# Router logits rebuilt as four column-tiled partial products plus a selection matmul, with the routing scratch buffers moved

A Trainium2 kernel in raw Bass, reviewed for correctness before it was run.

## The reference

~~~python
import jax, jax.numpy as jnp
from jax import lax
import numpy as np
D_MODEL = 1024
BATCH = 1
SEQ = 256
DEPTH = 1
DEC_BATCH = 1
DEC_SEQ = 1024
PAST_LEN = 512
GRID_W = 64
HEAD_DIM = 128
N_HEADS = D_MODEL // HEAD_DIM
N_KV_HEADS = N_HEADS // 4
Q_BLOCK = 128
ROPE_THETA = 10000.0
ATTN_W = N_HEADS * HEAD_DIM
KV_W = N_KV_HEADS * HEAD_DIM
POOL_WINDOWS = (2, 4, 8, 16)
POOL_GROUPS = len(POOL_WINDOWS)
POOL_W = D_MODEL // 2
POOL_GC = POOL_W // POOL_GROUPS
IN_W = ATTN_W + 2 * KV_W + POOL_W + 2 * D_MODEL
N_EXP_GROUPS = 4
EXP_PER_GROUP = 4
N_EXPERTS = N_EXP_GROUPS * EXP_PER_GROUP
TOP_K = 2
D_EXPERT = 256
EPS = 1e-6
kernel_name = "hybrid_diffusion_prefix_gqa_pool_hiermoe_step"
def rms_norm(x, g):
    xf = x.astype(jnp.float32)
    y = xf * lax.rsqrt(jnp.mean(xf * xf, axis=-1, keepdims=True) + EPS)
    return (y * g.astype(jnp.float32)).astype(x.dtype)
def axial_rope_tables(n_tokens):
    rows = n_tokens // GRID_W
    t = jnp.arange(rows * GRID_W)
    row = (t // GRID_W).astype(jnp.float32)
    col = (t % GRID_W).astype(jnp.float32)
    nf = HEAD_DIM // 4
    freq = ROPE_THETA ** (-jnp.arange(nf, dtype=jnp.float32) / nf)
    ang = jnp.concatenate([row[:, None] * freq, col[:, None] * freq], axis=-1)
    return jnp.cos(ang), jnp.sin(ang)
def apply_axial_rope(x, cos, sin):
    xf = x.astype(jnp.float32)
    half = HEAD_DIM // 2
    nf = half // 2
    c = cos[None, :, None, :]
    s = sin[None, :, None, :]
    def rot(xh, ch, sh):
        x1, x2 = xh[..., :nf], xh[..., nf:]
        return jnp.concatenate([x1 * ch - x2 * sh, x2 * ch + x1 * sh], axis=-1)
    xr = rot(xf[..., :half], c[..., :nf], s[..., :nf])
    xc = rot(xf[..., half:], c[..., nf:], s[..., nf:])
    return jnp.concatenate([xr, xc], axis=-1).astype(x.dtype)
def block_attention(q, k, v):
    b, lq = q.shape[0], q.shape[1]
    nb = lq // Q_BLOCK
    grp = N_HEADS // N_KV_HEADS
    qb = q.reshape(b, nb, Q_BLOCK, N_KV_HEADS, grp, HEAD_DIM).transpose(1, 0, 2, 3, 4, 5)
    scale = HEAD_DIM ** -0.5
    def one_block(qi):
        s = jnp.einsum('bqkgd,bskd->bkgqs', qi, k).astype(jnp.float32) * scale
        p = jax.nn.softmax(s, axis=-1).astype(v.dtype)
        return jnp.einsum('bkgqs,bskd->bqkgd', p, v)
    o = lax.map(one_block, qb)
    return o.transpose(1, 0, 2, 3, 4, 5).reshape(b, lq, ATTN_W)
def multiscale_pool(xp, w_pool, pool_scale):
    b, l, _ = xp.shape
    xf = xp.astype(jnp.float32)
    cs = jnp.concatenate([jnp.zeros((b, 1, POOL_W), jnp.float32), jnp.cumsum(xf, axis=1)], axis=1)
    t = jnp.arange(l)
    outs = []
    for gi, w in enumerate(POOL_WINDOWS):
        lo = jnp.clip(t - w // 2, 0, l)
        hi = jnp.clip(t + w // 2, 0, l)
        sl = slice(gi * POOL_GC, (gi + 1) * POOL_GC)
        csg = cs[:, :, sl]
        s = jnp.take(csg, hi, axis=1) - jnp.take(csg, lo, axis=1)
        cnt = (hi - lo).astype(jnp.float32)[None, :, None]
        outs.append(s / cnt - xf[:, :, sl])
    d = jnp.stack(outs, axis=2).astype(xp.dtype)
    y = jnp.einsum('blgc,gce->blge', d, w_pool).reshape(b, l, POOL_W)
    return y * pool_scale
def hierarchical_moe(h, w_rg, w_re, w_g, w_u, w_d):
    b, l, d = h.shape
    x = h.reshape(b * l, d)
    xf = x.astype(jnp.float32)
    g_logits = xf @ w_rg.astype(jnp.float32)
    p_group = jax.nn.softmax(g_logits, axis=-1)
    g_sel = jnp.argmax(g_logits, axis=-1)
    p_sel = jnp.take_along_axis(p_group, g_sel[:, None], axis=-1)
    e_logits = (xf @ w_re.astype(jnp.float32)).reshape(-1, N_EXP_GROUPS, EXP_PER_GROUP)
    e_in = jnp.take_along_axis(e_logits, g_sel[:, None, None], axis=1)[:, 0]
    top_v, top_i = lax.top_k(e_in, TOP_K)
    w_top = jax.nn.softmax(top_v, axis=-1) * p_sel
    eid = g_sel[:, None] * EXP_PER_GROUP + top_i
    gate = jnp.sum(jax.nn.one_hot(eid, N_EXPERTS, dtype=jnp.float32) * w_top[..., None], axis=1)
    hid = jax.nn.silu(jnp.einsum('td,edf->tef', x, w_g)) * jnp.einsum('td,edf->tef', x, w_u)
    hid = hid * gate[:, :, None].astype(hid.dtype)
    y = jnp.einsum('tef,efd->td', hid, w_d)
    return y.reshape(b, l, d)
def trunk_layer(x, cvec, rope, ctx_kv, lp):
    b, l, _ = x.shape
    mod = jnp.einsum('bd,de->be', jax.nn.silu(cvec), lp['w_ada']) + lp['b_ada']
    sh1, sc1, gt1, sh2, sc2, gt2 = jnp.split(mod[:, None, :], 6, axis=-1)
    h = rms_norm(x, lp['norm1_g']) * (1 + sc1) + sh1
    proj = h @ lp['w_in']
    cuts = [ATTN_W, ATTN_W + KV_W, ATTN_W + 2 * KV_W, ATTN_W + 2 * KV_W + POOL_W,
            ATTN_W + 2 * KV_W + POOL_W + D_MODEL]
    q, k, v, xp, ga, gb = jnp.split(proj, cuts, axis=-1)
    q = rms_norm(q.reshape(b, l, N_HEADS, HEAD_DIM), lp['q_norm_g'])
    k = rms_norm(k.reshape(b, l, N_KV_HEADS, HEAD_DIM), lp['k_norm_g'])
    v = v.reshape(b, l, N_KV_HEADS, HEAD_DIM)
    k_ctx_out, v_ctx_out = k, v
    if rope is not None:
        q = apply_axial_rope(q, rope[0], rope[1])
        k = apply_axial_rope(k, rope[0], rope[1])
    if ctx_kv is not None:
        k_all = jnp.concatenate([ctx_kv[0].astype(k.dtype), k], axis=1)
        v_all = jnp.concatenate([ctx_kv[1].astype(v.dtype), v], axis=1)
    else:
        k_all, v_all = k, v
    attn = block_attention(q, k_all, v_all)
    pool = multiscale_pool(xp, lp['w_pool'], lp['pool_scale'])
    merged = jax.nn.sigmoid(ga) * (attn @ lp['w_branch_a']) + jax.nn.sigmoid(gb) * (pool @ lp['w_branch_b'])
    x = x + gt1 * (merged @ lp['w_out'])
    h2 = rms_norm(x, lp['norm2_g']) * (1 + sc2) + sh2
    x = x + gt2 * hierarchical_moe(h2, lp['w_router_group'], lp['w_router_expert'],
                                   lp['w_exp_gate'], lp['w_exp_up'], lp['w_exp_down'])
    return x, k_ctx_out, v_ctx_out
def setup_inputs(seed: int = 0) -> dict:
    key = jax.random.key(seed)
    ks = jax.random.split(key, 26)
    f32 = jnp.float32
    nrm = lambda k, shape, s: jax.random.normal(k, shape, f32) * s
    return {
        'x_prompt': nrm(ks[0], (BATCH, SEQ, D_MODEL), 1.0),
        'x_sample': nrm(ks[1], (DEC_BATCH, DEC_SEQ, D_MODEL), 1.0),
        'cache_k': nrm(ks[2], (DEC_BATCH, DEPTH, PAST_LEN, N_KV_HEADS, HEAD_DIM), 1.0),
        'cache_v': nrm(ks[3], (DEC_BATCH, DEPTH, PAST_LEN, N_KV_HEADS, HEAD_DIM), 1.0),
        'c': nrm(ks[4], (DEC_BATCH, D_MODEL), 1.0),
        'c_ctx': nrm(ks[5], (D_MODEL,), 1.0),
        'norm1_g': 1.0 + nrm(ks[6], (DEPTH, D_MODEL), 0.02),
        'norm2_g': 1.0 + nrm(ks[7], (DEPTH, D_MODEL), 0.02),
        'w_ada': nrm(ks[8], (DEPTH, D_MODEL, 6 * D_MODEL), 0.5 * D_MODEL ** -0.5),
        'b_ada': nrm(ks[9], (DEPTH, 6 * D_MODEL), 0.02),
        'w_in': nrm(ks[10], (DEPTH, D_MODEL, IN_W), D_MODEL ** -0.5),
        'q_norm_g': 1.0 + nrm(ks[11], (DEPTH, HEAD_DIM), 0.02),
        'k_norm_g': 1.0 + nrm(ks[12], (DEPTH, HEAD_DIM), 0.02),
        'w_pool': nrm(ks[13], (DEPTH, POOL_GROUPS, POOL_GC, POOL_GC), POOL_GC ** -0.5),
        'pool_scale': 1.0 + nrm(ks[14], (DEPTH, POOL_W), 0.02),
        'w_branch_a': nrm(ks[15], (DEPTH, ATTN_W, D_MODEL), ATTN_W ** -0.5),
        'w_branch_b': nrm(ks[16], (DEPTH, POOL_W, D_MODEL), POOL_W ** -0.5),
        'w_out': nrm(ks[17], (DEPTH, D_MODEL, D_MODEL), D_MODEL ** -0.5),
        'w_router_group': nrm(ks[18], (DEPTH, D_MODEL, N_EXP_GROUPS), D_MODEL ** -0.5),
        'w_router_expert': nrm(ks[19], (DEPTH, D_MODEL, N_EXPERTS), D_MODEL ** -0.5),
        'w_exp_gate': nrm(ks[20], (DEPTH, N_EXPERTS, D_MODEL, D_EXPERT), D_MODEL ** -0.5),
        'w_exp_up': nrm(ks[21], (DEPTH, N_EXPERTS, D_MODEL, D_EXPERT), D_MODEL ** -0.5),
        'w_exp_down': nrm(ks[22], (DEPTH, N_EXPERTS, D_EXPERT, D_MODEL), D_EXPERT ** -0.5),
        'final_norm_g': 1.0 + nrm(ks[23], (D_MODEL,), 0.02),
    }
def reference(x_prompt, x_sample, cache_k, cache_v, c, c_ctx, norm1_g, norm2_g, w_ada, b_ada, w_in,
              q_norm_g, k_norm_g, w_pool, pool_scale, w_branch_a, w_branch_b, w_out,
              w_router_group, w_router_expert, w_exp_gate, w_exp_up, w_exp_down, final_norm_g):
    rope = axial_rope_tables(x_sample.shape[1])
    cvec_ctx = jnp.broadcast_to(c_ctx[None, :], (x_prompt.shape[0], D_MODEL))
    xp, xs = x_prompt, x_sample
    new_k, new_v = [], []
    for i in range(DEPTH):
        lp = {
            'norm1_g': norm1_g[i], 'norm2_g': norm2_g[i], 'w_ada': w_ada[i], 'b_ada': b_ada[i],
            'w_in': w_in[i], 'q_norm_g': q_norm_g[i], 'k_norm_g': k_norm_g[i],
            'w_pool': w_pool[i], 'pool_scale': pool_scale[i], 'w_branch_a': w_branch_a[i],
            'w_branch_b': w_branch_b[i], 'w_out': w_out[i], 'w_router_group': w_router_group[i],
            'w_router_expert': w_router_expert[i], 'w_exp_gate': w_exp_gate[i],
            'w_exp_up': w_exp_up[i], 'w_exp_down': w_exp_down[i],
        }
        xp, kc, vc = trunk_layer(xp, cvec_ctx, None, None, lp)
        new_k.append(kc)
        new_v.append(vc)
        xs, _, _ = trunk_layer(xs, c, rope, (cache_k[:, i], cache_v[:, i]), lp)
    y_prompt = rms_norm(xp, final_norm_g)
    y_sample = rms_norm(xs, final_norm_g)
    new_cache_k = jnp.stack(new_k, axis=1)
    new_cache_v = jnp.stack(new_v, axis=1)
    return (y_prompt, y_sample, new_cache_k, new_cache_v)
_drawn_inputs = setup_inputs
def setup_inputs(seed=0):
    import zlib
    import numpy as np
    out = dict(_drawn_inputs(seed))
    spreads = {}
    factors = {'cache_k': 8.0,
     'cache_v': 8.0,
     'norm1_g': 2.887,
     'norm2_g': 5.567,
     'q_norm_g': 8.0,
     'k_norm_g': 3.092,
     'pool_scale': 8.0,
     'final_norm_g': 2.902}
    for name, (base, spread) in spreads.items():
        noise = np.random.default_rng([zlib.crc32(name.encode()), seed]).standard_normal(out[name].shape)
        drawn = base * np.exp(spread * noise) if base else spread * noise
        out[name] = __import__('jax').numpy.asarray(drawn.astype(out[name].dtype))
    for name, factor in factors.items():
        out[name] = (out[name] * factor).astype(out[name].dtype)
    return out
~~~

## The kernel before

This version passed the check below.

Parts that the change does not touch are left out, as marked.

~~~python
from collections import namedtuple
from contextlib import ExitStack
import numpy as np
import concourse.bass as bass
from concourse import mybir
ALU = mybir.AluOpType
ACT = mybir.ActivationFunctionType
AX = mybir.AxisListType
F32 = mybir.dt.float32
F32R = mybir.dt.float32r
I32 = mybir.dt.int32
P = 128
D = 1024
CTX, LAT, PAST = 256, 1024, 512
TOK = CTX + LAT
TILES = TOK // P
CTX_TILES = CTX // P
KC = D // P
HEADS, KV, HD = 8, 2, 128
GRP = HEADS // KV
KEYS = TOK + PAST
KEY_TILES = KEYS // P
LAT_KEYS = LAT + PAST
EG, EPG, NE, FE = 4, 4, 16, 256
NR = EG + NE
EPS = 1e-6
GRID_W, THETA = 64, 10000.0
PAIR = 2 * P
QUAD = 32
N_ADA = 6 * D // PAIR
GROUPS = [(0, 512), (512, 512), (1024, 256)]
STREAMS = [(0, CTX), (CTX, LAT)]
PADW = 8
XPW = 4 * PADW + TOK
XSEG = [(PADW, 0, CTX), (3 * PADW + CTX, CTX, LAT)]
HALF = TILES // 2
HOME, T = 2, 108
FILLS = -(-TOK // T)
HOMES = HOME * NE
WHOLE = float(3 << 22)
SPARE = max(min(k * -(-(TOK - HOME * T) // T), (2 * TOK - (HOME * T - T + 1) * k) // T) for k in range(1, NE + 1))
SLOTS = HOMES + SPARE
# ... lines 43 to 55 left out
def build(nc, io, last_block=99):
    with ExitStack() as ctx:
# ... lines 58 to 61 left out
        passed = nc.alloc_semaphore("passed")
        def sem(name):
            early.append(nc.alloc_semaphore(name))
            return early[-1]
        KB = 1024
        RA, RHL, RKV, RW, RS, RC = 0, 40 * KB, 120 * KB, 176 * KB, 200 * KB, 205 * KB
        psum = ctx.enter_context(nc.psum_tensor("psum", [P, 4096], F32))
# ... lines 69 to 151 left out
        XP_PAIRS, GATE_PAIRS, Q_PAIRS = 2, 7, 4
        G0, Q0, K0, V0, L0 = 2, 9, 13, 14, 15
        N_PAIRS = 16
# ... lines 155 to 157 left out
        AUX = (3072, 3584)
        ROWS_AT = AUX[0]
        SCALE = HD ** -0.5
        SHORTS = 4
        SHORT_PV = 1024
        def turned_at(z, c):
            return par_sets[z == 0] + 512 * c
        FIRST = (0, 4, 1, 5, 2, 6, 3, 7)
        X_BUFS = 3
# ... lines 167 to 172 left out
        with nc.Block() as block:
            @block.sync
            def _(sp):
                sp.dma_start(cc[:], io["cvec"]).then_inc(s["c_in"], 16)
                for t in range(TILES):
                    sp.dma_start(xt[:, t, :], io["x"][t]).then_inc(x_in[t], 16)
                    if t == 0:
                        sp.dma_start(ident[:], io["ident"]).then_inc(s["consts"], 16)
                    if t == 1:
                        sp.dma_start(vecs[:], io["vecs"]).then_inc(s["consts"], 16)
                for i, b in enumerate(FIRST):
                    if i >= 6:
# ... lines 185 to 228 left out
                for c in range(4):
                    sp.wait_ge(s["py_out"], 3 * (c + 1))
                    sp.dma_start(io["poolT"][c], sq[c % 2][:]).then_inc(s["py_st"], 16)
                    sp.wait_ge(s["py_st"], 16 * (c + 1))
                    if c == 0:
# ... lines 234 to 258 left out
            def _(pe):
                def turn_x(t):
                    pe.wait_ge(s["x_scaled"], t + 1)
                    if t == 0:
                        pe.wait_ge(s["consts"], 32)
                    if t >= X_BUFS:
                        pe.wait_ge(s["xT_outa"], t - X_BUFS + 1)
# ... lines 266 to 355 left out
                def pooled(c):
                    for q, (g, w) in enumerate(GROUPS):
# ... lines 358 to 360 left out
                        pe.matmul(psum[:, AUX[n % 2]:AUX[n % 2] + w], wpool[:, c, :], dpool[:, c, g:g + w],
                                  start=True, stop=True).then_inc(s["py_ps"], 1)
                project(Q0, 0, hooks={2 * c: lambda c=c: pooled(c) for c in range(4)})
                pe.wait_ge(s["py_out"], 12)
# ... lines 365 to 442 left out
            def _(act):
# ... lines 444 to 506 left out
                def square(n, j):
# ... lines 508 to 510 left out
                    else:
                        act.wait_ge(s["ss_mm"], 2 * n + 1)
                    nc.scalar.activation(sq[j][:], psum[:, par_sets[j]:par_sets[j] + TOK], ACT.Square).then_inc(s[f"sq_r{j}"], 1)
                def sums_out(n, j):
                    act.wait_ge(s["ss_mm"], 2 * n + j + 1)
# ... lines 516 to 552 left out
                def short_exp(z):
                    act.wait_ge(s["s_neg_max"], z + 1)
                    act.wait_ge(s["s_turned"], 2 * z)
                    for g in range(GRP):
                        nc.scalar.activation(sprob[:, g, :], psum[:, AUX[0] + CTX * g:AUX[0] + CTX * (g + 1)], ACT.Exp,
                                             bias=short_nmax[:, g:g + 1], scale=q_tab[:, z % 2, z // 2, 0, g:g + 1], accum_out=short_sum[:, g:g + 1]).then_inc(s["s_exped"], 1)
                def short_turned(z):
                    act.wait_ge(s["s_turned"], 2 * z + 1)
# ... lines 561 to 644 left out
            def _(dve):
# ... lines 646 to 659 left out
                nc.vector.tensor_copy(csq[:], cs[:].rearrange("p k q -> p q k")).then_inc(s["csq_r"], 1)
                dve.wait_ge(s["consts"], 32)
                own.step(nc.vector.reduce_sum(sel[:], ident[:].rearrange("p (j r) -> p r j", r=QUAD), AX.X))
                dve.sem_inc(s["c_silu"], 1)
# ... lines 664 to 828 left out
                def short_low(z):
                    dve.wait_ge(s["s_scored"], z + 1)
                    dve.wait_ge(s["s_exped"], GRP * z)
                    own.step(nc.vector.reduce_max(short_max_[:], psum[:, AUX[0]:AUX[0] + GRP * CTX].rearrange("p (g k) -> p g k", k=CTX), AX.X))
                    nc.vector.tensor_tensor(short_nmax[:], short_max_[:], q_tab[:, z % 2, z // 2, 1, :], ALU.mult).then_inc(s["s_neg_max"], 1)
                def short_norm(z):
                    dve.wait_ge(s["s_exped"], GRP * (z + 1))
# ... lines 836 to 866 left out
        pool_lo = at("pool_lo", [P, 4, TOK], F32R, RKV + 20 * KB)
        pool_raw = [at(f"pool_raw{k}", [P, TOK], F32, o) for k, o in enumerate((RS, RW + 16 * KB, RHL + 10 * KB, RHL + 15 * KB))]
        mrow = [at(f"mrow{m}", [P, P], F32, RKV + 52 * KB + 512 * m) for m in range(2)]
        wb_hi = [at(f"wb_hi{q}", [P, 4, P], F32R, RW + 4 * q * KB) for q in range(4)]
        wb_raw = [at(f"wb_raw{q}", [P, 4, P], F32, RW + (4 * q + 2) * KB) for q in range(4)]
        wb_lo = [at(f"wb_lo{q}", [P, 4, P], F32R, RW + (4 * q + 2) * KB) for q in range(4)]
        A_AT = (RW + 16 * KB, RW + 8 * KB)
# ... lines 874 to 876 left out
        merged = at("merged", [P, KC, TOK], F32, RA)
        wo_hi = [at(f"wo_hi{k}", [P, D], F32R, RKV + 4 * k * KB) for k in range(KC)]
        WO_AT = [RKV + (32 + 4 * k) * KB for k in range(6)] + [RW, RW + 4 * KB]
        wo_raw = [at(f"wo_raw{k}", [P, D], F32, WO_AT[k]) for k in range(KC)]
        wo_lo = [at(f"wo_lo{k}", [P, D], F32R, WO_AT[k]) for k in range(KC)]
        mh = [at(f"mh{j}", [P, KC, P], F32R, A_AT[j]) for j in range(2)]
        ml = [at(f"ml{j}", [P, KC, P], F32R, A_AT[j] + 4 * KB) for j in range(2)]
        x1 = at("x1", [P, TILES, D], F32, RHL)
        gt1_row, m2_row, sh2_row = ([at(f"{n}{q}", [P, KC, P], F32, RHL + (o + 4 * q) * KB) for q in range(2)]
                                    for n, o in (("gt1_row", 40), ("m2_row", 48), ("sh2_row", 56)))
        h2 = [at(f"h2_{j}", [P, D], F32, RHL + (64 + 4 * j) * KB) for j in range(2)]
        gt2_row = [at(f"gt2_row{q}", [P, KC, P], F32, RA + (16 + 4 * q) * KB) for q in range(2)]
        x1T = at("x1T", [P, KC, P], F32, RHL + 72 * KB)
        route = at("route", [P, ROUTE_W], F32, RHL + 76 * KB)
        w_route = at("w_route", [P, KC, NR], F32, RHL + 79 * KB + 256)
        w_scaled = at("w_scaled", [P, 2, KC, NR], F32, RS)
        before_r = at("before_r", [P, P], F32R, RS + 1280)
        ones_r = at("ones_r", [P, P], F32R, RS + 1792)
        shift_logit = at("shift_logit", [P, 2, NR], F32, RS + 2304)
        logits = at("logits", [P, TILES, NR], F32, RS + 2560)
        for n in ("b_hi b_lo a_hi a_lo wo_hi wo_lo at_hi at_lo pl_hi pl_lo rows_ps rows_r rows_st mmB mmA b_out a_out a_in0 a_in1 ga_in merged last "
                  "mh ml mmO o_gated o_x1 sq rt turned x1T logit cst_ps consts wr w_scaled casts h2 h2_st0 h2_st1").split():
            s["m_" + n] = sem("b3_" + n)
        b_in = [sem(f"b3_b_in{q}") for q in range(4)]
        landed = [sem(f"b3_landed{t}") for t in range(TILES)]
        GB_IN, WO_IN = 16, 32
        X_IN = [48] * KC + [16] * (TILES - KC)
        Y_IN = [n + 16 for n in X_IN]
        loaded = [sem(f"b3_loaded{k}") for k in range(6)]
        row_in = {(n, q): loaded[2 * i + q] for i, n in enumerate(("m2", "sh2", "gt1")) for q in range(2)}
        POOL_IN = 16
        ROW_IN = {"m2": 32, "sh2": 32, "gt1": 16}
        ROW_AT = {"gt1": 2 * KC, "sh2": 3 * KC, "gt2": 5 * KC, "m2": 6 * KC}
        def row_of(name, q):
            a = 2 * ROW_AT[name]
            return io["rows"][a:a + 2 * KC, :].rearrange("(c q) n -> q c n", q=2)[q:q + 1].broadcast_to([P, KC, P])
        prob = [at(f"prob{j}", [P, GRP, LAT_KEYS], F32, RHL + 24 * j * KB) for j in range(2)]
        pT_hi = [[at(f"pT_hi{b}_{j}", [P, GRP * P], F32R, RHL + (48 + 8 * b + 4 * j) * KB) for j in range(2)] for b in range(3)]
        pT_lo = [[at(f"pT_lo{b}_{j}", [P, GRP * P], F32R, RHL + (50 + 8 * b + 4 * j) * KB) for j in range(2)] for b in range(3)]
        q_hi = [at(f"q_hi{j}", [P, GRP, P], F32R, RHL + (72 + 4 * j) * KB) for j in range(2)]
        q_lo = [at(f"q_lo{j}", [P, GRP, P], F32R, RHL + (74 + 4 * j) * KB) for j in range(2)]
        v_hi = at("v_hi", [P, KEY_TILES, KV * HD], F32R, RKV + 42 * KB)
        v_lo = at("v_lo", [P, KEY_TILES, KV * HD], F32R, RKV + 28 * KB)
        inv_row = at("inv_row", [P, GRP, P], F32, RW + 21 * KB)
        TP, PV, SPREAD = 2048, 3584, 1536
# ... lines 922 to 926 left out
        def latent(u, kv):
            qt = u - 8 * kv
            return Unit(u, kv, (qt + CTX_TILES) * P, None, LAT_KEYS, CTX)
        def rows_of_q(x):
            return q_tab[:, bass.ds(x.u - 8 * x.kv + CTX_TILES, 1), x.kv, :, :].rearrange("p t c g -> p (t c) g")
        units = [latent(u, u // 8)._replace(par=u % 2) for u in range(16)]
        def uses(x, g):
# ... lines 934 to 954 left out
        def first_unit(x):
            return isinstance(x.u, int) and x.u == 0
        def scores_at(x, g):
            return g % 2 * (2048 if first_unit(x) else 512)
        def keys_at(g, b):
            return 512 * ((b + 2) % 3 if g % 2 else b)
        def split_rows(kv, g):
            return slice(None), slice(CTX_TILES + 3 * g, CTX_TILES + 3 * g + 3), slice(kv * HD, (kv + 1) * HD)
        r_at = [RKV + 32 * KB]
        def routed(name, shape, dt=F32):
            r_at[0] += (4 * int(np.prod(shape[1:])) + 31) // 32 * 32
            return at(name, shape, dt, r_at[0] - (4 * int(np.prod(shape[1:])) + 31) // 32 * 32)
        EARLY = TILES - 3
        PARTS = [(0, EARLY), (EARLY, TILES)]
        e_at = [RA + 32 * KB]
        def early_routed(name, shape, dt=F32):
            e_at[0] += (4 * int(np.prod(shape[1:])) + 31) // 32 * 32
            return at(name, shape, dt, e_at[0] - (4 * int(np.prod(shape[1:])) + 31) // 32 * 32)
        gmax, psel, v1, v2, wexp = (early_routed(n, [P, TILES]) for n in ("gmax", "psel", "v1", "v2", "wexp"))
        rsub, geq, gsel = (early_routed(n, [P, TILES, EG]) for n in ("rsub", "geq", "gsel"))
        e_in, eeq, rest = (early_routed(n, [P, TILES, EPG]) for n in ("e_in", "eeq", "rest"))
        pick = [early_routed(f"pick{c}", [P, TILES, EPG]) for c in range(2)]
        picks = early_routed("picks", [P, TILES, EPG])
        by_expert = early_routed("by_expert", [P, TILES, EG, EPG])
        either = early_routed("either", [P, TILES, NE], F32R)
        row = early_routed("row", [P, TILES, NE])
        chosen_tok = early_routed("chosen_tok", [P, 2, TILES, NE])
        rsum = early_routed("rsum", [P, TILES])
        pos = early_routed("pos", [P, 2, TILES])
        hotT = early_routed("hotT", [P, 2, TILES, HOMES], F32R)
        assert e_at[0] <= RHL
        hot_e = [at(f"hot_e{c}", [P, EARLY, T], F32R, RHL + (40 + 8 * c) * KB) for c in range(2)]
        full = at("full", [P, TILES, NE], F32, RHL + 51 * KB)
        by_pick = at("by_pick", [P, 2, TILES, NE], F32, RS + 3424)
        hot_l = routed("hot_l", [P, 2, TILES - EARLY, T], F32R)
        count = routed("count", [P, NE])
        fills = routed("fills", [P, NE, FILLS])
        starts = routed("starts", [P, NE])
        sums = routed("sums", [P, NE, NE])
        past = routed("past", [P, SPARE, NE])
        owner = routed("owner", [P, SPARE])
        first = routed("first", [P, 2, TILES])
        posA, posB = (routed(n, [P, 2 * TILES]) for n in ("posA", "posB"))
        above = routed("above", [P, 2, TILES, HOMES])
        hotB = routed("hotB", [P, 2 * TILES, T], F32R)
        hotW = routed("hotW", [P, 2 * TILES, 2, HOMES], F32R)
        above_s = at("above_s", [P, 2 * TILES, SPARE], F32, RA)
        hotT_s = at("hotT_s", [P, 2 * TILES, SPARE], F32R, RA + 3 * KB)
        hotW_s = at("hotW_s", [P, 2 * TILES, 2, SPARE], F32R, RA + 6 * KB)
# ... lines 1004 to 1007 left out
        assert r_at[0] <= RC
        k_at = [RHL + 56 * KB]
        def kept(name, shape, dt):
            k_at[0] += (4 * int(np.prod(shape[1:])) + 31) // 32 * 32
            return at(name, shape, dt, k_at[0] - (4 * int(np.prod(shape[1:])) + 31) // 32 * 32)
        ids = kept("ids", [P, SLOTS], I32)
        wrow = kept("wrow", [P, SPARE], I32)
# ... lines 1015 to 1020 left out
        n_tiles, ends = (kept(n, [P, NE], F32) for n in ("n_tiles", "ends"))
        assert k_at[0] <= RHL + 60 * KB
        o = 0
        tabs = {}
# ... lines 1025 to 1035 left out
        xg = [at(f"xg{j}", [P, D], F32, RA + (32 + 4 * j) * KB) for j in range(2)]
        xT = [at(f"xT{q}", [P, KC, 4 * T], F32R, (RW + 8 * KB, RHL + 60 * KB)[q]) for q in range(2)]
        yst = [at(f"yst{j}", [P, D], F32, RHL + (40 + 4 * j) * KB) for j in range(2)]
        yst_last = at("yst_last", [P, D], F32, RA + 36 * KB)
        gu_x, gu_s = ([at(f"{n}{c}", [P, 2, 2 * T], F32, RHL + o * KB + 1728 * c) for c in range(2)] for n, o in (("gu_x", 74), ("gu_s", 48)))
        sig, hid = ([at(f"{n}{c}", [P, 2 * T], F32, RHL + o * KB + 896 * c) for c in range(2)] for n, o in (("sig", 52), ("hid", 54)))
        hid_hi = [at(f"hid_hi{q}", [P, 2, 2 * T], F32R, (RS + 2 * KB, RHL + 78 * KB)[q]) for q in range(2)]
        hid_lo = [at(f"hid_lo{q}", [P, 2, 2 * T], F32R, (RW + 22 * KB, RS)[q]) for q in range(2)]
        x_s = at("x_s", [P, KC, T], F32, RW + 8 * KB)
        sig_s, hid_s = (at(n, [P, 2, P], F32, RHL + o * KB) for n, o in (("sig_s", 48), ("hid_s", 49)))
# ... lines 1046 to 1050 left out
        XT_PS, GU_PS, HT_PS, Y_PS = 2048, ((0, 512), (1024, 1536)), 1024, 3072
# ... lines 1052 to 1083 left out
        LG, SHIFT, COUNTS, IDS, WEIGHTS = 3072, 3584, 512, 3840, 1536
        RANKS = (3584, 0)
        IDS_S = 1024
        TURN = 2048
# ... lines 1088 to 1092 left out
        BY_PE = (0, 1, 2, 3, 4, 6, 8)
        BY_DVE = [t for t in range(TILES) if t not in BY_PE]
# ... lines 1095 to 1100 left out
        with nc.Block() as block:
            @block.sync
            def _(sp):
# ... lines 1104 to 1143 left out
                def store_h2(t):
                    sp.wait_ge(s["m_h2"], t + 1)
                    sp.dma_start(io["h2d"][t * P:(t + 1) * P, :], h2[t % 2][:]).then_inc(s[f"m_h2_st{t % 2}"], 16)
                load_gb(0)
                load_gb(1)
# ... lines 1149 to 1181 left out
                load_row("gt1", gt1_row, 1)
                sp.dma_start(w_route[:], io["w_route"]).then_inc(s["m_wr"], 16)
                load_row("m2", m2_row, 0)
                load_row("sh2", sh2_row, 0)
# ... lines 1186 to 1319 left out
            def _(pe):
                def head(x, g):
# ... lines 1322 to 1332 left out
                    for b in range(3):
# ... lines 1334 to 1340 left out
                        pe.matmul(o, qh[:, g, :], kT_lo[:, x.kv, k], start=False, stop=False)
                        pe.matmul(o, ql[:, g, :], kT_hi[:, x.kv, k], start=False, stop=True).then_inc(s["a_scored"], 1)
                def values(x, c):
                    b, g = c % 3, c // 3
# ... lines 1345 to 1399 left out
                def product(o, w_h, w_l, a_hi, a_lo, depth, sem_, ready=lambda k: None):
                    for k in range(depth):
                        ready(k)
                        for a, b in ((w_h, a_hi), (w_h, a_lo), (w_l, a_hi)):
                            for g, w in GROUPS:
                                mm = pe.matmul(psum[:, o + g:o + g + w], a[:, k, :], b[:, k, g:g + w],
                                               start=(k == 0 and a is w_h and b is a_hi), stop=(k == depth - 1 and a is w_l))
                    mm.then_inc(sem_, 1)
                pe.wait_ge(s["a_exped"], 4 * 16)
                pe.wait_ge(s["a_row"], 17)
                pe.transpose(psum[0:12 * KC, LG:LG + P], mods[:].rearrange("p c q -> p (c q)"), ident[:])
                pe.transpose(psum[0:2 * KC, LG + P:LG + 2 * P], m2[:].rearrange("p c q -> p (c q)"), ident[:]).then_inc(s["m_rows_ps"], 1)
                def pool_ready(k):
                    pe.wait_ge(s["m_pl_hi"], k + 1)
# ... lines 1414 to 1421 left out
                pe.wait_ge(s["m_at_lo"], KC)
                for c in range(KC):
                    pe.wait_ge(s["m_a_hi"], c + 1)
                    pe.wait_ge(s["m_a_lo"], c + 1)
                    if c < 2:
                        pe.wait_ge(s["m_b_out"], KC - 1 + c)
                    else:
                        pe.wait_ge(s["m_a_out"], c - 1)
                    product(par_sets[c % 2], wa_hi[c % 2], wa_lo[c % 2], h_hi, h_lo, KC, s["m_mmA"])
                def turn(t):
                    pe.wait_ge(s["m_o_x1"], t + 1)
                    pe.wait_ge(s["m_x1T"], t)
                    for k in range(KC):
                        mm = pe.transpose(psum[:, TURN + k * P:TURN + (k + 1) * P], x1[:, t, k * P:(k + 1) * P], ident[:])
                    mm.then_inc(s["m_turned"], 1)
                def logit(t):
                    pe.wait_ge(s["m_x1T"], t + 1)
                    if t >= EARLY:
                        pe.wait_ge(s["r_mask"], 1)
                    pe.wait_ge(s["m_w_scaled"], 2)
                    for k in range(KC):
                        mm = pe.matmul(psum[:, LG + t * NR:LG + (t + 1) * NR], x1T[:, k, :], w_scaled[:, int(t >= CTX_TILES), k, :],
                                       start=(k == 0), stop=(k == KC - 1))
                    mm.then_inc(s["m_logit"], 1)
                def shift():
                    pe.wait_ge(s["m_wr"], 16)
                    for q in range(2):
                        for k in range(KC):
                            mm = pe.matmul(psum[:, SHIFT + q * NR:SHIFT + (q + 1) * NR], mods[:, 3 * KC + k, q:q + 1].broadcast_to([P, P]), w_route[:, k, :],
                                           start=(k == 0), stop=(k == KC - 1))
                    mm.then_inc(s["m_cst_ps"], 1)
                masks = either[:].rearrange("p t e -> p (t e)")
                def early_ranks():
                    pe.wait_ge(s["r_mask"], 2)
                    pe.wait_ge(s["m_casts"], 2)
                    n = EARLY * NE
                    pe.matmul(psum[:, RANKS[0]:RANKS[0] + n], before_r[:], masks[:, 0:n], start=True, stop=False)
                    for d in range(1, EARLY):
                        mm = pe.matmul(psum[:, RANKS[0] + d * NE:RANKS[0] + n], ones_r[:], masks[:, 0:n - d * NE], start=False, stop=(d == EARLY - 1))
                    mm.then_inc(s["r_ranks"], 1)
                def early_totals():
                    pe.wait_ge(s["m_o_gated"], TILES - 1)
                    n = TILES - EARLY
                    for t in range(EARLY):
                        pe.matmul(psum[:, RANKS[1]:RANKS[1] + n * NE].rearrange("p (t e) -> p t e", e=NE), ones_r[:],
                                  either[:, t:t + 1, :].broadcast_to([P, n, NE]), start=(t == 0), stop=False)
                def token_ids(hot, c, t, first=False, last=False):
# ... lines 1469 to 1474 left out
                def out(t):
                    j = t % 2
                    o = 1024 * j
                    if t == 1:
                        pe.wait_ge(s["m_last"], len(GROUPS))
                    elif t >= 2:
                        pe.wait_ge(s["m_o_gated"], t - 1)
# ... lines 1482 to 1486 left out
                        pe.wait_ge(s["m_wo_lo"], KC)
                    for k in range(KC):
                        if t == TILES - 1 and k == 2:
                            early_ranks()
                        if t == 0 and k == KC - 1:
                            pe.wait_ge(s["m_mh"], 2)
                        for w in (wo_hi, wo_lo):
                            for h in range(2):
                                pe.matmul(psum[:, o + 512 * h:o + 512 * (h + 1)], mh[j][:, k, :], w[k][:, 512 * h:512 * (h + 1)],
                                          start=(k == 0 and w is wo_hi), stop=False)
                        if t and k == 4:
                            turn(t - 1)
                    pe.wait_ge(s["m_ml"], t + 2)
                    for k in range(KC):
                        if t and k == 4:
                            logit(t - 1)
                        for h in range(2):
                            mm = pe.matmul(psum[:, o + 512 * h:o + 512 * (h + 1)], ml[j][:, k, :], wo_hi[k][:, 512 * h:512 * (h + 1)],
                                           start=False, stop=(k == KC - 1))
                    mm.then_inc(s["m_mmO"], 1)
                    if t == 1:
                        shift()
                for t in range(TILES):
                    out(t)
                early_totals()
                early_ids()
                turn(TILES - 1)
                logit(TILES - 1)
                pe.wait_ge(s["r_mask"], 3)
                late = masks[:, EARLY * NE:]
                n = (TILES - EARLY) * NE
                pe.matmul(psum[:, RANKS[1]:RANKS[1] + n], before_r[:], late, start=False, stop=False)
                for d in range(1, TILES - EARLY):
                    mm = pe.matmul(psum[:, RANKS[1] + d * NE:RANKS[1] + n], ones_r[:], late[:, 0:n - d * NE], start=False, stop=(d == TILES - EARLY - 1))
                mm.then_inc(s["r_ranks"], 1)
                pe.matmul(psum[:, COUNTS:COUNTS + TILES * NE], ones_r[:], masks, start=True, stop=True).then_inc(s["r_ranks"], 1)
                for c in range(2):
                    pe.wait_ge(s["r_onehot"], 2 + c)
                    for t in range(EARLY, TILES):
                        mm = token_ids(hot_l[:, c, t - EARLY, :], c, t, last=(c == 1 and t == TILES - 1))
                mm.then_inc(s["r_ids_ps"], 1)
                def slot_weights(c):
                    pe.wait_ge(s["r_onehot"], 4)
# ... lines 1530 to 1535 left out
                def turn(e, r):
# ... lines 1537 to 1545 left out
                    for k in range(KC):
                        mm = pe.transpose(dst[:, k // 4, k % 4, :], xg[r][0:T, k * P:(k + 1) * P], ident[0:T, 0:T])
                    mm.then_inc(s["e_turned"], 1)
                def gate_up(e, q, c):
# ... lines 1550 to 1655 left out
            def _(act):
# ... lines 1657 to 1714 left out
                act.wait_ge(s["m_rows_ps"], 1)
                nc.scalar.copy(mrow[0][0:12 * KC, :], psum[0:12 * KC, LG:LG + P]).then_inc(s["m_rows_r"], 1)
                nc.scalar.copy(mrow[1][0:2 * KC, :], psum[0:2 * KC, LG + P:LG + 2 * P]).then_inc(s["m_rows_r"], 1)
                def b_high(n):
                    act.wait_ge(b_in[n % 4], 16 * (n // 4 + 1))
# ... lines 1720 to 1737 left out
                def high(t, ks=slice(0, KC)):
                    nc.scalar.copy(mh[t % 2][:, ks, :], merged[:, ks, t * P:(t + 1) * P]).then_inc(s["m_mh"], 1)
                act.wait_ge(s["m_mmA"], KC - 1)
                act.wait_ge(s["m_merged"], KC - 1)
                high(0, slice(0, KC - 1))
                act.wait_ge(s["m_last"], 1)
                high(0, slice(KC - 1, KC))
                act.wait_ge(s["m_mmA"], KC)
                high(1)
                act.wait_ge(s["m_last"], len(GROUPS))
                for t in range(TILES):
                    if t + 2 < TILES:
                        act.wait_ge(s["m_mmO"], t + 1)
                        high(t + 2)
                    act.wait_ge(s["m_o_x1"], t + 1)
                    nc.scalar.activation(h2[t % 2][:], x1[:, t, :], ACT.Square, accum_out=ssq[:, t:t + 1]).then_inc(s["m_sq"], 1)
                    act.wait_ge(s["m_sq"], t + 1)
                    nc.scalar.activation(rstd[:, t:t + 1], ssq[:, t:t + 1], ACT.Sqrt, bias=eps[:], scale=1.0 / D).then_inc(s["m_rt"], 1)
                    if t == 4:
                        act.wait_ge(s["m_consts"], 16)
                        nc.scalar.copy(before_r[:], tabs["before"]).then_inc(s["m_casts"], 1)
                        nc.scalar.copy(ones_r[:], ones[:].broadcast_to([P, P])).then_inc(s["m_casts"], 1)
                    act.wait_ge(s["m_turned"], t + 1)
                    act.wait_ge(s["m_logit"], t)
                    nc.scalar.copy(x1T[:].rearrange("p k n -> p (k n)"), psum[:, TURN:TURN + D]).then_inc(s["m_x1T"], 1)
                act.wait_ge(s["m_mmO"], TILES)
                for c in range(2):
                    act.wait_ge(s[f"e_gu_in0{c}"], 16)
                    nc.scalar.copy(gu_hi[0][:, c], gu_raw[0][:, c]).then_inc(s["e_gu_hi"], 1)
                act.wait_ge(s["r_g_max"], 2)
                nc.scalar.activation(rsub[:], rsub[:], ACT.Exp).then_inc(s["r_e_sum"], 1)
                act.wait_ge(s["r_e_dif"], 2)
                nc.scalar.activation(wexp[:], v2[:], ACT.Exp).then_inc(s["r_e_w"], 1)
                def x_high(e, q, r):
                    act.wait_ge(s["e_turned"], 2 * e + r + 1)
                    if later(e, 2):
                        act.wait_ge(s["e_gu"], 2 * e - 2)
                    nc.scalar.copy(xT[q][:, :, r * T:(r + 1) * T].rearrange("p (b k) t -> p b k t", b=2),
                                   turned_at(Y_PS if at_start(e, r) else XT_PS)).then_inc(s["e_x_hi"], 1)
                def gu_high(e, q, c):
                    act.wait_ge(s[f"e_gu_in{q}{c}"], 8 * (e - q) + 16)
# ... lines 1779 to 1856 left out
            def _(dve):
# ... lines 1858 to 1970 left out
                    dve.wait_ge(s["m_mmA"], c + 1)
                    own.step(tt(stage[:], stage[:], psum[:, par_sets[c % 2]:par_sets[c % 2] + TOK], ALU.mult))
                    dve.sem_inc(s["m_a_out"], 1)
                    tt(merged[:, c, :], merged[:, c, :], stage[:], ALU.add).then_inc(s["m_merged"], 1)
                wo_low(KC - 1)
                def low(t, n, ks=slice(0, KC)):
                    dve.wait_ge(s["m_mh"], n)
                    tt(ml[t % 2][:, ks, :], merged[:, ks, t * P:(t + 1) * P], mh[t % 2][:, ks, :], ALU.subtract).then_inc(s["m_ml"], 1)
                low(0, 1, slice(0, KC - 1))
                dve.wait_ge(s["m_ga_in"], 16 * KC)
                dve.wait_ge(s["m_mmA"], KC)
                for g, w in GROUPS:
                    gated(KC - 1, g, w).then_inc(s["m_last"], 1)
                low(0, 2, slice(KC - 1, KC))
                low(1, 3)
                dve.wait_ge(s["m_wr"], 16)
                for q in range(2):
                    tt(w_scaled[:, q, :, :], w_route[:], m2[:, :, q:q + 1].broadcast_to([P, KC, NR]), ALU.mult).then_inc(s["m_w_scaled"], 1)
                rows = "p k n -> p (k n)"
                def add_out(t):
                    q, o = int(t >= CTX_TILES), 1024 * (t % 2)
                    dve.wait_ge(s["m_mmO"], t + 1)
                    dve.wait_ge(row_in["gt1", q], ROW_IN["gt1"])
                    if t >= 2:
                        dve.wait_ge(s[f"m_h2_st{t % 2}"], 16 * (t // 2))
                    own.step(tt(h2[t % 2][:], psum[:, o:o + D], gt1_row[q][:].rearrange(rows), ALU.mult))
                    dve.sem_inc(s["m_o_gated"], 1)
                    dve.wait_ge(landed[t], X_IN[t])
                    tt(x1[:, t, :], x1[:, t, :], h2[t % 2][:], ALU.add).then_inc(s["m_o_x1"], 1)
                def inverse_root(t):
                    r, a, b = rstd[:, t:t + 1], nsq[:, t:t + 1], ntmp[:, t:t + 1]
                    dve.wait_ge(s["m_rt"], t + 1)
                    own.step(ts(a, ssq[:, t:t + 1], 1.0 / D, EPS, ALU.mult, ALU.add))
# ... lines 2004 to 2008 left out
                def modulate(t):
                    q = int(t >= CTX_TILES)
                    dve.wait_ge(row_in["m2", q], ROW_IN["m2"])
                    dve.wait_ge(row_in["sh2", q], ROW_IN["sh2"])
                    own.step(nc.vector.scalar_tensor_tensor(h2[t % 2][:], x1[:, t, :], rstd[:, t:t + 1], m2_row[q][:].rearrange(rows), ALU.mult, ALU.mult))
                    tt(h2[t % 2][:], h2[t % 2][:], sh2_row[q][:].rearrange(rows), ALU.add).then_inc(s["m_h2"], 1)
                def halves(x):
                    return x.rearrange("p c t (e h) -> p c t h e", h=HOME)
                def choose(a, b):
                    g4, g44 = [P, b - a, EG], [P, b - a, EG, EPG]
                    desc = tabs["desc"].unsqueeze(1).broadcast_to(g4)
                    def first_max(hot, eq, x, top):
                        own.step(nc.vector.reduce_max(top, x, AX.X))
                        own.step(tt(eq, x, top.unsqueeze(2).broadcast_to(g4), ALU.is_equal))
                        own.step(tt(eq, eq, desc, ALU.mult))
                        own.step(nc.vector.reduce_max(rsum[:, a:b], eq, AX.X))
                        own.step(tt(hot, eq, rsum[:, a:b].unsqueeze(2).broadcast_to(g4), ALU.is_equal))
                    dve.wait_ge(s["m_logit"], b)
                    own.step(tt(logits[:, a:b, :], psum[:, LG + a * NR:LG + b * NR].rearrange("p (t n) -> p t n", n=NR),
                                rstd[:, a:b].unsqueeze(2).broadcast_to([P, b - a, NR]), ALU.mult))
                    dve.wait_ge(s["m_consts"], 16)
                    if b < TILES:
                        dve.sem_inc(s["r_mask"], 1)
                    for q, (c, d) in enumerate(((a, CTX_TILES), (max(a, CTX_TILES), b))):
                        if c < d:
                            own.step(tt(logits[:, c:d, :], logits[:, c:d, :], shift_logit[:, q:q + 1, :].broadcast_to([P, d - c, NR]), ALU.add))
                    gl, group = logits[:, a:b, 0:EG], gsel[:, a:b]
                    first_max(group, geq[:, a:b], gl, gmax[:, a:b])
                    own.step(tt(rsub[:, a:b], gl, gmax[:, a:b].unsqueeze(2).broadcast_to(g4), ALU.subtract))
                    dve.sem_inc(s["r_g_max"], 1)
                    el = logits[:, a:b, EG:NR].rearrange("p t (g e) -> p t g e", e=EPG)
                    own.step(tt(by_expert[:, a:b], el, group.unsqueeze(3).broadcast_to(g44), ALU.mult))
                    own.step(nc.vector.reduce_sum(e_in[:, a:b], by_expert[:, a:b].rearrange("p t g e -> p t e g"), AX.X))
                    first_max(pick[0][:, a:b], eeq[:, a:b], e_in[:, a:b], v1[:, a:b])
                    own.step(nc.vector.scalar_tensor_tensor(rest[:, a:b], pick[0][:, a:b], -3.0e38, e_in[:, a:b], ALU.mult, ALU.add))
# ... lines 2044 to 2243 left out
                def gate(t):
                    dve.wait_ge(landed[t], Y_IN[t])
                    tt(y[t][:], y[t][:], gt2_row[int(t >= CTX_TILES)][:].rearrange("p k n -> p (k n)"), ALU.mult).then_inc(s["f_gated"], 1)
                def join(t):
                    dve.wait_ge(s["f_gated"], t + 1)
# ... lines 2249 to 2274 left out
ROUTE_TABLES = [("desc", EG), ("before", P), ("tile0", FILLS), ("upto", NE * NE), ("home", NE), ("slot", SLOTS), ("token", TILES),
                ("col", P), ("row", 1), ("trash", SLOTS)]
ROUTE_W = sum(w for _, w in ROUTE_TABLES)
# ... lines 2278 to 2335 left out
def kernel(**inputs):
# ... lines 2337 to 2343 left out
    io = {name: nc.dram_tensor("in_" + name, a.shape, f32, kind="ExternalInput").ap() for name, a in arrays.items()}
    for name, shape in (("y", (TOK, D)), ("out_k", (KV, HD, CTX)), ("out_v", (KV, HD, CTX))):
        io[name] = nc.dram_tensor(name, shape, f32, kind="ExternalOutput").ap()
    for name, shape in (("gates", (2 * KC, P, TOK)), ("poolT", (4, P, TOK)), ("rows", (14 * KC, P)), ("csd", (2, D)), ("h2d", (TOK, D)), ("y_sum", (TOK + 3 * P, D))):
        io[name] = nc.dram_tensor(name, shape, f32).ap()
# ... lines 2349 to 2353 left out
~~~

## The change

The router logits of each token tile were eight fp32 matmuls with the 128-column `x1T` chunks as stationary operand. The change makes the 20 router columns, zero-padded to 32, the stationary operand and runs the eight chunks in the four column strips of the array, two chunks per strip. ScalarE copies the four partial sums to SBUF, and one matmul with a 0/1 matrix `sel_r` adds them and turns them back to tokens by logits. The small buffers around `RS` are moved to make room for the padded weights.

~~~diff
--- before.py
+++ after.py
@@ -888,15 +888,17 @@
         gt2_row = [at(f"gt2_row{q}", [P, KC, P], F32, RA + (16 + 4 * q) * KB) for q in range(2)]
         x1T = at("x1T", [P, KC, P], F32, RHL + 72 * KB)
         route = at("route", [P, ROUTE_W], F32, RHL + 76 * KB)
         w_route = at("w_route", [P, KC, NR], F32, RHL + 79 * KB + 256)
-        w_scaled = at("w_scaled", [P, 2, KC, NR], F32, RS)
-        before_r = at("before_r", [P, P], F32R, RS + 1280)
-        ones_r = at("ones_r", [P, P], F32R, RS + 1792)
-        shift_logit = at("shift_logit", [P, 2, NR], F32, RS + 2304)
-        logits = at("logits", [P, TILES, NR], F32, RS + 2560)
+        w_scaled = at("w_scaled", [P, 2, KC, QUAD], F32, RS)
+        before_r = at("before_r", [P, P], F32R, RS + 2048)
+        ones_r = at("ones_r", [P, P], F32R, RS + 2560)
+        shift_logit = at("shift_logit", [P, 2, NR], F32, RS + 3072)
+        sel_r = at("sel_r", [P, QUAD], F32, RS + 4608)
+        parts_sb = q_tab[:].rearrange("p t v c g -> p (t v c g)")[:, 0:P]
+        logits = at("logits", [P, TILES, NR], F32, RHL + 43 * KB)
         for n in ("b_hi b_lo a_hi a_lo wo_hi wo_lo at_hi at_lo pl_hi pl_lo rows_ps rows_r rows_st mmB mmA b_out a_out a_in0 a_in1 ga_in merged last "
-                  "mh ml mmO o_gated o_x1 sq rt turned x1T logit cst_ps consts wr w_scaled casts h2 h2_st0 h2_st1").split():
+                  "mh ml mmO o_gated o_x1 sq rt turned x1T parts parts_r logit cst_ps consts wr w_scaled casts h2 h2_st0 h2_st1").split():
             s["m_" + n] = sem("b3_" + n)
         b_in = [sem(f"b3_b_in{q}") for q in range(4)]
         landed = [sem(f"b3_landed{t}") for t in range(TILES)]
         GB_IN, WO_IN = 16, 32
@@ -984,9 +986,9 @@
         hotT = early_routed("hotT", [P, 2, TILES, HOMES], F32R)
         assert e_at[0] <= RHL
         hot_e = [at(f"hot_e{c}", [P, EARLY, T], F32R, RHL + (40 + 8 * c) * KB) for c in range(2)]
         full = at("full", [P, TILES, NE], F32, RHL + 51 * KB)
-        by_pick = at("by_pick", [P, 2, TILES, NE], F32, RS + 3424)
+        by_pick = at("by_pick", [P, 2, TILES, NE], F32, RS + 3264)
         hot_l = routed("hot_l", [P, 2, TILES - EARLY, T], F32R)
         count = routed("count", [P, NE])
         fills = routed("fills", [P, NE, FILLS])
         starts = routed("starts", [P, NE])
@@ -1433,17 +1435,20 @@
                     pe.wait_ge(s["m_x1T"], t)
                     for k in range(KC):
                         mm = pe.transpose(psum[:, TURN + k * P:TURN + (k + 1) * P], x1[:, t, k * P:(k + 1) * P], ident[:])
                     mm.then_inc(s["m_turned"], 1)
+                def logit_parts(t):
+                    pe.wait_ge(s["m_x1T"], t + 1)
+                    pe.wait_ge(s["m_w_scaled"], 4)
+                    for k in range(KC):
+                        c = k % 4 * QUAD
+                        mm = pe.matmul(psum[c:c + QUAD, TURN:TURN + P], w_scaled[:, int(t >= CTX_TILES), k, :], x1T[:, k, :], start=(k < 4), stop=(k >= 4))
+                    mm.then_inc(s["m_parts"], 1)
                 def logit(t):
-                    pe.wait_ge(s["m_x1T"], t + 1)
+                    pe.wait_ge(s["m_parts_r"], t + 1)
                     if t >= EARLY:
                         pe.wait_ge(s["r_mask"], 1)
-                    pe.wait_ge(s["m_w_scaled"], 2)
-                    for k in range(KC):
-                        mm = pe.matmul(psum[:, LG + t * NR:LG + (t + 1) * NR], x1T[:, k, :], w_scaled[:, int(t >= CTX_TILES), k, :],
-                                       start=(k == 0), stop=(k == KC - 1))
-                    mm.then_inc(s["m_logit"], 1)
+                    pe.matmul(psum[:, LG + t * NR:LG + (t + 1) * NR], parts_sb, sel_r[:, 0:NR], start=True, stop=True).then_inc(s["m_logit"], 1)
                 def shift():
                     pe.wait_ge(s["m_wr"], 16)
                     for q in range(2):
                         for k in range(KC):
@@ -1498,8 +1503,10 @@
                             turn(t - 1)
                     pe.wait_ge(s["m_ml"], t + 2)
                     for k in range(KC):
                         if t and k == 4:
+                            logit_parts(t - 1)
+                        if t and k == 7:
                             logit(t - 1)
                         for h in range(2):
                             mm = pe.matmul(psum[:, o + 512 * h:o + 512 * (h + 1)], ml[j][:, k, :], wo_hi[k][:, 512 * h:512 * (h + 1)],
                                            start=False, stop=(k == KC - 1))
@@ -1510,8 +1517,9 @@
                     out(t)
                 early_totals()
                 early_ids()
                 turn(TILES - 1)
+                logit_parts(TILES - 1)
                 logit(TILES - 1)
                 pe.wait_ge(s["r_mask"], 3)
                 late = masks[:, EARLY * NE:]
                 n = (TILES - EARLY) * NE
@@ -1759,8 +1767,10 @@
                         nc.scalar.copy(ones_r[:], ones[:].broadcast_to([P, P])).then_inc(s["m_casts"], 1)
                     act.wait_ge(s["m_turned"], t + 1)
                     act.wait_ge(s["m_logit"], t)
                     nc.scalar.copy(x1T[:].rearrange("p k n -> p (k n)"), psum[:, TURN:TURN + D]).then_inc(s["m_x1T"], 1)
+                    act.wait_ge(s["m_parts"], t + 1)
+                    nc.scalar.copy(parts_sb, psum[:, TURN:TURN + P]).then_inc(s["m_parts_r"], 1)
                 act.wait_ge(s["m_mmO"], TILES)
                 for c in range(2):
                     act.wait_ge(s[f"e_gu_in0{c}"], 16)
                     nc.scalar.copy(gu_hi[0][:, c], gu_raw[0][:, c]).then_inc(s["e_gu_hi"], 1)
@@ -1982,11 +1992,15 @@
                 for g, w in GROUPS:
                     gated(KC - 1, g, w).then_inc(s["m_last"], 1)
                 low(0, 2, slice(KC - 1, KC))
                 low(1, 3)
+                dve.wait_ge(s["m_last"], len(GROUPS))
+                nc.vector.memset(w_scaled[:], 0.0).then_inc(s["m_w_scaled"], 1)
+                nc.vector.reduce_sum(sel_r[:], ident[:].rearrange("p (j r) -> p r j", r=QUAD), AX.X).then_inc(s["m_w_scaled"], 1)
                 dve.wait_ge(s["m_wr"], 16)
+                dve.wait_ge(s["m_w_scaled"], 1)
                 for q in range(2):
-                    tt(w_scaled[:, q, :, :], w_route[:], m2[:, :, q:q + 1].broadcast_to([P, KC, NR]), ALU.mult).then_inc(s["m_w_scaled"], 1)
+                    tt(w_scaled[:, q, :, 0:NR], w_route[:], m2[:, :, q:q + 1].broadcast_to([P, KC, NR]), ALU.mult).then_inc(s["m_w_scaled"], 1)
                 rows = "p k n -> p (k n)"
                 def add_out(t):
                     q, o = int(t >= CTX_TILES), 1024 * (t % 2)
                     dve.wait_ge(s["m_mmO"], t + 1)
~~~

## The check

The check is the build for the chip, then a run in the instruction-level simulator with its race detector on. The run must end, and the outputs must be finite and agree with the reference within bounds. The ways it can end:

A. it passes
B. a data race: two accesses to the same memory (SBUF, PSUM or DRAM) that nothing orders, a PSUM bank conflict among them
C. a semaphore race: a wait that different increments can meet, or an increment or clear that is not ordered with a wait and can change what the wait sees
D. deadlock or hang: instructions wait on each other for ever, whether the build finds the cycle, the simulator stops, or the run times out
E. NaN or inf turns up in an output or on the way
F. wrong values: finite, but they differ from the reference by more than the check allows
G. a read of memory that was never written or still holds another tile's data, or an access out of bounds
H. the build refuses the kernel: no space, an operand or instruction that the hardware rules do not allow, or a check of the builder such as low-precision accumulation
I. the chip stops the program with an error

## The review, before the run

**PSUM at `TURN` (banks 4 and 5).** `turn(t)` writes it, ACT copies it to `x1T`, `logit_parts(t)` overwrites its first 128 columns, and ACT reads those into `parts_sb`.
- Parts after the copy: `pe.wait_ge(s["m_x1T"], t + 1)`.
- ACT's read after the parts: `act.wait_ge(s["m_parts"], t + 1)`.
- The next `turn(t + 1)` has no wait of its own on `m_parts_r`. It follows `logit(t)` in PE order, and `logit(t)` holds `pe.wait_ge(s["m_parts_r"], t + 1)`.
- After tile 9, the expert transposes at `XT_PS = 2048` also follow `logit(9)`. Safe.

**Accumulation flags.** Chunks 0–3 start and chunks 4–7 add, on partitions `k % 4 * 32`. The Trainium skill's PSUM page says a first matmul clears bits per bank and 32-partition quadrant, so the four groups do not clear one another. All 128 partitions by 128 columns are written before ACT reads. The increment sits on the last matmul, and matmuls finish in order.

**`parts_sb` and `x1T` reuse.** ACT waits `m_logit >= t` before it rewrites either for tile t. That covers `logit(t-1)` and, by PE order, `logit_parts(t-1)`. Safe.

**`w_scaled` counts.** The memset makes 1, `sel_r` 2, and the two products 3 and 4. PE waits for 4, which covers `sel_r` too. DVE waits for 1 before overwriting the memset. Both early increments come from one in-order engine, as with `m_last`.

**SBUF at `RS` (5120 bytes).**
- `w_scaled` 0–2048, `before_r` to 2560, `ones_r` to 3072.
- `shift_logit` 3072–3232, `by_pick` 3264–4544, `sel_r` 4608–4736. None overlap.
- The earlier tenant is probably `stage`; the new wait on `m_last` 3 precedes the memset, and ACT has the same wait before it writes `before_r`.
- `hid_hi[0]` (2048–3776) and `hid_lo[1]` (0–1728) come after expert matmuls that follow the last routing matmuls on PE.

**`logits` at `RHL + 43 KB`.** It takes 800 bytes from 44032. `hot_e[0]` ends at 40960 + 3024 = 43984, so there is no overlap. It lies in `gt1_row[0]`, whose last read is `add_out(1)` under `own.step`; `choose(0, 7)` waits for seven logits. `yst[0]` comes later, after expert outputs that depend on the finished routing.

**Bank 6 (`LG`).** The `r_mask` wait for t >= 7 is kept, so PE does not write while DVE reads the first seven tiles. Each logit is one start-and-stop matmul, and clearing bits does not touch earlier columns.

**Deadlock.** ACT trip t now also needs `logit_parts(t)`, which lies in `out(t+1)` behind `m_ml >= t + 3`. That is `low(t+1)`, which needs `high(t+1)`, issued in ACT trip t-1. The end of `out(t+1)` already depended on ACT's `x1T` copy of trip t. ACT trip t+1 starts with a wait on `m_mmO` for that same `out(t+1)` (for t + 1 < 8), or on `m_o_x1`, which follows it. No new cycle appears. At the tail, `turn(9)`, `logit_parts(9)` and `logit(9)` match ACT trip 9.

**Values.** `sel_r[p, r]` is 1 where p % 32 = r, matching partition 32j + r of the parts. Padding rows are zero from the memset and meet zero rows of `sel_r[:, 0:NR]`. The products stay fp32; only the order of addition changes, so a routing flip would need a near tie.

**Legality.** Stationary 128 by 32, output starting at partitions 0, 32, 64 and 96, moving width 128: allowed. The earlier `sel` in the first block suggests the same quadrant scheme is already in use.

**Least trust.** `parts_sb` borrows `q_tab`, whose allocation is not shown. The indexing implies 10·2·2·4 = 160 floats, enough for 128. The visible reads belong to attention, which ends before `m_o_x1`. An unseen alias there whose accesses nothing orders would be a race. Two more semaphores are also allocated, and the total is not visible.

Chances: A 0.85, B 0.05, C 0.01, D 0.02, E 0.01, F 0.02, G 0.01, H 0.03, I 0.00.

Forecast: A

## The result

The version passed the check. It also gave the right result on a Trainium2 chip.

## An earlier try

An earlier version of this change failed with a data race:

~~~text
RaceCondition: Single-core race (core 0)
WRITE(sel_r_3139) without proper synchronization with prior op READ(stage_95) which is DVE instruction #942, but this WRITE is only synchronized with DVE instructions through #941.
Prior Instruction I-10373 : DVE TensorTensor wait:S[b4_dve_c]>=10 out=[dt.float32@merged_3092_set+9984:[[10240, 128], [1, 256]]] in=[dt.float32@merged_3092_set+9984:[[10240, 128], [1, 256]], dt.float32@stage_95_set+1024:[[1280, 128], [1, 256]]] op=AluOpType.add  update:S[b3_last]++1
Current Instruction I-10379 : DVE TensorReduce out=[dt.float32@sel_r_3139_set:[[32, 128], [1, 32]]] in=[dt.float32@ident_49_set:[[128, 128], [1, 32], [32, 4]]] op=AluOpType.add axis=AxisListType.X  update:S[b3_w_scaled]++1
~~~

From that version to this one:

~~~diff
--- before.py
+++ after.py
@@ -1987,18 +1987,19 @@
                     dve.wait_ge(s["m_mh"], n)
                     tt(ml[t % 2][:, ks, :], merged[:, ks, t * P:(t + 1) * P], mh[t % 2][:, ks, :], ALU.subtract).then_inc(s["m_ml"], 1)
                 low(0, 1, slice(0, KC - 1))
                 dve.wait_ge(s["m_ga_in"], 16 * KC)
                 dve.wait_ge(s["m_mmA"], KC)
                 for g, w in GROUPS:
                     gated(KC - 1, g, w).then_inc(s["m_last"], 1)
                 low(0, 2, slice(KC - 1, KC))
                 low(1, 3)
+                dve.wait_ge(s["m_last"], len(GROUPS))
                 nc.vector.memset(w_scaled[:], 0.0).then_inc(s["m_w_scaled"], 1)
                 nc.vector.reduce_sum(sel_r[:], ident[:].rearrange("p (j r) -> p r j", r=QUAD), AX.X).then_inc(s["m_w_scaled"], 1)
                 dve.wait_ge(s["m_wr"], 16)
                 dve.wait_ge(s["m_w_scaled"], 1)
                 for q in range(2):
                     tt(w_scaled[:, q, :, 0:NR], w_route[:], m2[:, :, q:q + 1].broadcast_to([P, KC, NR]), ALU.mult).then_inc(s["m_w_scaled"], 1)
                 rows = "p k n -> p (k n)"
                 def add_out(t):
                     q, o = int(t >= CTX_TILES), 1024 * (t % 2)
~~~

## Which parts matter

Each of these was run through the same check:

- the change without its part at lines 1763 to 1988 (from `act.wait_ge(s["m_mmO"], TILES)`) of the kernel before: was refused by the build ("AssertionError: tensor_tensor free size mismatch: AP[0] has 256 elements per partition, AP[1] has 160 elements per partition /   line 2357, in kernel: build(nc, io) /   line 1864, in build: @block.vector")

## Why

**The reused bytes at `RS`.** The earlier try decides this place. It failed because the write of `sel_r` was not ordered behind DVE instruction #942, a read of `stage` on the same engine.

The message gives `stage` rows of 1280 floats and a read of floats 1024–1279, the third group of `GROUPS`. `RS` to `RC` is 5 KB, exactly one such row. With `stage` based at `RS`, the read covers bytes 4096–5119, and `sel_r` takes bytes 4608–4735.

Only the last of the three `gated` calls reads there. Code order on DVE did not satisfy the detector, which found the write of `sel_r` synchronized with DVE only through #941. The sole difference in the passing version is `dve.wait_ge(s["m_last"], len(GROUPS))`. Each of the three calls carries `.then_inc(s["m_last"], 1)`, so 3 means that all three have finished. They stand earlier in DVE's own code, so the wait cannot hang. By this layout a wait for 1 or 2 would leave the same read open (not run).

**`w_scaled`.** The memset must land before the two products write `[..., 0:NR]`; `dve.wait_ge(s["m_w_scaled"], 1)` orders them. The memset, `sel_r` and the two products make four increments, and PE waits for 4. Had the old wait for 2 stayed, PE could have read weights before the products (not run). The memset also keeps the earlier tenant's bytes out of the twelve padding columns.

**The slice.** The run without lines 1763 to 1988 was refused: 8·32 = 256 elements against 8·20 = 160. This shows that `0:NR` is needed. Since it stopped at the build, it says nothing of the waits or the ACT copy removed with it.

**PSUM at `TURN`.** For each tile the order is `turn`, the copy to `x1T`, `logit_parts`, the copy to `parts_sb`, then the next `turn`. The first links are `m_turned`, `m_x1T` and `m_parts`.

The last link is indirect. `turn` waits on `m_o_x1` and `m_x1T`, not on `m_parts_r`, but `logit(t)` precedes `turn(t + 1)` on PE and holds `pe.wait_ge(s["m_parts_r"], t + 1)`. Moving `logit` behind the next `turn` would lose that order (not run).

**`x1T` and `parts_sb` across tiles.** `act.wait_ge(s["m_logit"], t)` stands before both ACT copies. Reaching t means that `logit(t-1)` is done, and with it the earlier `logit_parts(t-1)`. `m_parts` and `m_parts_r` each receive ten increments for ten trips.

**Accumulation.** Chunks k and k+4 share the partitions from `k % 4 * QUAD`, with `start=(k < 4)`. The Trainium skill's PSUM page says that a starting matmul clears the written-bits of one bank on the quadrants it writes. Four groups open in four quadrants therefore leave one another alone. Two such groups in one quadrant would not.

**Values.** `sel_r[p, r]` is 1 where p mod 32 equals r, so the last matmul adds the four strips and returns tokens by logits.

**Not settled.** Apart from the `m_last` wait, no part was tried alone; the slice was removed together with the ACT copy, the memset, `sel_r` and their waits. The passing run shows that borrowing `q_tab` raised no race, but its definition and last reads are left out. The outputs agreed within bounds; how near any routing choice came to a tie is not shown.

## On a chip

The result states that this version also gave the right result on a Trainium2 chip, so the agreement of the simulator and the silicon is shown for that run. What stays open is other timings of the engines and any gain in speed, on which nothing is shown. The quadrant-wise clearing that the four strips need is stated as measured on trn2 in the Trainium skill's PSUM page.

## The review in hindsight

The forecast A was right. The step that decided it was "The earlier tenant is probably `stage`; the new wait on `m_last` 3 precedes the memset". That is the very line whose absence made the earlier try fail. The guess about the tenant was good: the race report names `stage` over the bytes of `sel_r`.

The step could have been taken further. `sel_r` at byte 4608 falls within the part of `stage` that belongs to the third group, so the wait must be for all three groups. The review accepted the value 3 without that arithmetic.

It placed the least trust in `parts_sb` borrowing `q_tab`, because the allocation could not be seen. That was a fair doubt, and the run raised no race there. The place that had failed before was the reused space at `RS`, which the review closed in one sentence.

Its chain for `TURN`, from `logit(t)` through `m_parts_r` to the next `turn`, and its count of four for `m_w_scaled` both hold line by line.

## What to carry to other kernels

When a small buffer moves into space that a larger tensor used, work out which part of the old tensor it covers and check that the new write is ordered behind every access to that part. The detector asks for that order even when the old reader and the new writer sit on the same engine: the earlier try failed on exactly that. When several accumulation groups are open at once in a PSUM bank, check that each has its own 32-partition quadrant before giving each its own start flag.
